# A change to a kernel

A Trainium2 kernel in raw Bass. Each change is traced through the code before it is run; then its result is given, and at the end why.

## The inputs

From the reference program:

~~~python
D_MODEL = 1024
BATCH = 1
SEQ = 512
DEPTH = 1
CHUNK = 64
Q_BLOCK = 128
EPS = 1e-6
POOL_WIDTH = D_MODEL // 4
POOL_WINDOWS = (2, 4, 8, 16)
POOL_GROUPS = len(POOL_WINDOWS)
POOL_GROUP = POOL_WIDTH // POOL_GROUPS
GLA_WIDTH = D_MODEL // 4
GLA_HEADS = 4
GLA_HEAD_DIM = GLA_WIDTH // GLA_HEADS
GLA_GATE_RANK = 16
GLA_TAU = 16.0
FOX_WIDTH = D_MODEL - POOL_WIDTH - GLA_WIDTH
FOX_HEAD_DIM = 64
FOX_HEADS = FOX_WIDTH // FOX_HEAD_DIM
D_FF = ((-(-8 * D_MODEL // 3)) + 255) // 256 * 256
IN_SIZES = (POOL_WIDTH,
            GLA_WIDTH, GLA_WIDTH, GLA_WIDTH, GLA_WIDTH,
            GLA_GATE_RANK,
            FOX_WIDTH, FOX_WIDTH, FOX_WIDTH,
            FOX_HEADS)
IN_WIDTH = sum(IN_SIZES)
MLA_HEADS = 8
MLA_NOPE = 64
MLA_ROPE = 32
MLA_V = 64
MLA_Q_RANK = 384
MLA_KV_RANK = 256
ROPE_BASE = 10000.0
MLA_WIDTH = MLA_HEADS * MLA_V
DSA_HEADS = 8
DSA_HEAD_DIM = 64
DSA_WIDTH = DSA_HEADS * DSA_HEAD_DIM
IDX_HEADS = 8
IDX_DIM = 32
TOPK_MAX = 256
REL_BUCKETS = 32
def setup_inputs(seed=0):
    out = dict(first_inputs(seed))
    for name, value in second_inputs(seed + 1).items():
        if name != "x":
            out[name + "_2"] = value
    return out
def setup_inputs(seed=0):
    import zlib
    import numpy as np
    out = dict(_drawn_inputs(seed))
    spreads = {}
    factors = {'ln1': 3.177,
     'b_a': 3.667,
     'gla_gn': 7.651,
     'ln2': 3.874,
     'norm_g_2': 4.293,
     'g_q_lat_2': 8.0,
     'g_kv_lat_2': 8.0}
    for name, (base, spread) in spreads.items():
        noise = np.random.default_rng([zlib.crc32(name.encode()), seed]).standard_normal(out[name].shape)
        drawn = base * np.exp(spread * noise) if base else spread * noise
        out[name] = __import__('jax').numpy.asarray(drawn.astype(out[name].dtype))
    for name, factor in factors.items():
        out[name] = (out[name] * factor).astype(out[name].dtype)
    return out
~~~

## The kernel

This version passes the check below. Parts that the changes do not touch are left out, as marked.

~~~python
from contextlib import ExitStack
import numpy as np
import concourse.bass as bass
from concourse import mybir
from concourse.alu_op_type import AluOpType as ALU
F32 = mybir.dt.float32
F32R = mybir.dt.float32r
BF16 = mybir.dt.bfloat16
ACT = mybir.ActivationFunctionType
AX = mybir.AxisListType.X
D = 1024
T = 512
# ... lines 13 to 21 stand in the diff
BIG = 1.0e30
GONE = -3.0e38
REL = 640
NST, NW = 3, 4
RANKS = 3
LN_EXP = "natural_log_exp_and_others"
OFF = {1: 0, 2: 256, 3: 640}
O_POOL, O_GQ, O_GK, O_GV, O_GG, O_GA = 0, 256, 512, 768, 1024, 1280
O_FQ, O_FK, O_FV, O_FF = 1296, 1808, 2320, 2832
P_QL, P_CKV, P_KR, P_ZA = 0, 384, 640, 672
P_QB, P_KB, P_VB, P_ZB = 1184, 1696, 2208, 2720
P_QI, P_KI, P_WI, P_GA, P_GB = 3232, 3488, 3520, 3528, 4552
VEC = {}
_at = 0
for _name, _n in (("ln1", 8), ("ln2", 8), ("ln_f", 8), ("norm_g_2", 8), ("final_g_2", 8),
                  ("pool_scale", 2), ("b_a", 2), ("gla_gn", 2), ("g_q_lat_2", 3),
                  ("g_kv_lat_2", 2), ("b_f", 1)):
    VEC[_name] = (_at, _n)
    _at += _n
NVEC = _at
class Signal:
    def __init__(self, sem, by=1):
        self.sem, self.by, self.n, self.total, self.value = sem, by, 0, 0, {}
    def tick(self, *names):
        self.n += self.by
        for name in names:
            self.value[name] = self.n
        return self.sem, self.by
    def __call__(self, name=None):
        return self, name
    def start_over(self):
        self.total, self.n = self.n, 0
class Queue:
    def __init__(self, e, counting=False):
        self.e, self.counting, self.passed = e, counting, {}
    def wait_ge(self, *points):
        if self.counting:
            return
        need = {}
        for point in points:
            if point is None:
                continue
            signal, name = point
            value = signal.total if name is None else signal.value[name]
            if value > max(self.passed.get(id(signal), 0), need.get(id(signal), (0, 0))[1]):
                need[id(signal)] = signal, value
        for key, (signal, value) in need.items():
            self.passed[key] = value
            self.e.wait_ge(signal.sem, value)
# ... lines 71 to 90 left out
def weave(main, side, per):
# ... lines 92 to 94 left out
    for n, _ in enumerate(main):
        due += rates[min(n, len(rates) - 1)]
        while live and due >= 1:
            due -= 1
            got = next(side, "end")
# ... lines 100 to 110 left out
def cols(c0, n=128):
    return tuple(range(c0, c0 + n))
# ... lines 113 to 119 left out
def build(nc, wall, xT, vecs, wa, wp, relb, cf, cph, coh, cb, scratch, outT):
    plan = []
    ctx = ExitStack()
    with ctx:
        KB = 1024
        place = {"at": 16896}
        def at(name, shape, dt, off):
            return nc.alloc_sbuf_tensor_at(name, shape, dt, offset=off)
        def fixed(name, shape, dt=F32):
            size = int(np.prod(shape[1:])) * (2 if dt == BF16 else 4)
            t = at(name, shape, dt, place["at"])
            place["at"] += (size + 31) // 32 * 32
            return t
        X = fixed("X", [128, NK, T])
        HH = fixed("HH", [128, NK, T], F32R)
        HL = fixed("HL", [128, NK, T], F32R)
# ... lines 136 to 139 left out
        RT_at = place["at"]
        RT = fixed("RT", [128, T])
        bias_2 = at("bias_2", [128, 384], F32, RT_at)
        f_rows = at("f_rows", [24, T], F32, RT_at)
# ... lines 144 to 149 left out
        Rf_at = place["at"]
        Rf = fixed("Rf", [128, T])
        rtok = fixed("rtok", [128, 24])
        SS = at("SS", [128, 6, 512], F32, place["at"])
        acc0 = fixed("acc0", [128, T])
        acc1_at = place["at"]
        acc = [acc0, fixed("acc1", [128, T])]
        sq_at = [place["at"], place["at"] + 4 * T]
        sqb = [fixed("sq0", [128, T]), fixed("sq1", [128, T])]
        tmp_at = place["at"]
        tmpb = [fixed("tmp0", [128, T]), fixed("tmp1", [128, T])]
        tmp_r = [at(f"tmp{i}_r", [128, T], F32R, tmp_at + 4 * T * i) for i in range(2)]
# ... lines 162 to 165 left out
        w_sm = at("w_sm", [128, NK, 32], F32, acc1_at + KB)
        rbs = fixed("rbs", [32, 8])
        wa_sb = at("wa_sb", [128, 256], F32, Rf_at)
        wp_sb = at("wp_sb", [128, 2, 128], F32, Rf_at + KB)
        gmask = at("gmask", [128, 128], F32, acc1_at)
        gones = at("gones", [128, 128], F32, acc1_at + 512)
        R = (place["at"] + 511) // 512 * 512
        assert R + 94 * KB <= 229368, R + 94 * KB - 229368
        def sub(name, shape, dt, off):
            return at(name, shape, dt, R + int(off * KB))
# ... lines 176 to 213 left out
        NB = ("A11", "A12", "A22", "s1", "s2", "s3", "s4")
# ... lines 215 to 217 left out
        GA = sub("GA", [128, 6, 2, T], F32R, 70)
# ... lines 219 to 221 left out
        c_p, c_u2 = at("c_p", [128, 256], F32, Rf_at), at("c_u2", [128, 256], F32, Rf_at + KB)
        c_u3 = at("c_u3", [128, 256], F32, RT_at)
# ... lines 224 to 237 left out
        sq0, sq1 = (at(f"sq{i}_late", [128, T], F32R, o) for i, o in enumerate(sq_at))
# ... lines 239 to 279 left out
        w_hi, w_low_v, w_low_g = signal("w_hi"), signal("w_low_v"), signal("w_low_g")
        fill = signal("fill")
        hi, low = signal("hi"), signal("low")
        square, square_v, total_v, total_g = signal("square"), signal("square_v"), signal("total_v"), signal("total_g")
        dense, sums = signal("dense"), signal("sums")
# ... lines 285 to 297 left out
        gate_up, gate_up_g, merge = signal("gate_up"), signal("gate_up_g"), signal("merge")
        norm2_v, norm2_g, norm2_a = signal("norm2_v"), signal("norm2_g"), signal("norm2_a")
# ... lines 300 to 315 left out
        slots = {"next": 0, "user": [None] * (2 * NW)}
        NUP = NU - 2 * (NPAIR - OLD_PAIRS)
        block_at, managed, line_up = {}, set(), []
        count = {"tile": 0, "split": 0, "unit": 0}
        now = {"low": w_low_v, "due": 0.0, "per": 0.0, "product": None, "ahead": NST}
# ... lines 321 to 325 left out
        def slot(n, user):
            if slots["next"] % (2 * NW) + n > 2 * NW:
                slots["next"] += 1
            at_s = slots["next"] % (2 * NW)
            slots["next"] += n
# ... lines 331 to 333 left out
        def split():
            u = count["split"]
            if u < NUP:
                count["split"] += 1
                unit_low[u] = now["low"] if now["low"] != "dma" else w_low_d[u % NW]
                line_until(("unit", u))
                do("split", u=u, ahead=now["ahead"], before=before_of[u])
# ... lines 341 to 344 left out
                return
            while item not in block_at and (item[0] != "unit" or item[1] not in unit_at):
                got = line_up.pop(0)
                if got[0] == "unit":
                    unit_at[got[1]], before_of[got[1]] = slot(2, got)
                else:
                    block_at[got] = slot(1, ("block", got))
        def tile(what):
            t = count["tile"]
            count["tile"] += 1
            plan.append(what)
            while count["split"] <= min(t // UT + 2, NUP - 1) and count["split"] not in managed:
                split()
            return t
        def step_behind():
            for work in (first, behind):
                while work:
                    got = next(work[0], "end")
                    if got == "end":
                        work.pop(0)
                    elif got == "not yet":
                        break
                    else:
                        return
        def go_behind():
            now["due"] = now["due"] + now["per"] if first or behind else 0.0
            while now["due"] >= 1 and (first or behind):
                now["due"] -= 1
                step_behind()
        HALVES = {"h1": (HH, HL), "h2": (HH, HL), "h3": (HH, HL), "mix": (MH, ML), "lk": (LKH, LKL), "lq": (LQH, LQL),
# ... lines 375 to 383 stand in the diff
            c = max(c for c in range(5) if CHUNKS[c] <= j)
            return f"gu{c}", j - CHUNKS[c]
        def product(name, mat, k0, column, x, n, out, x0=0, ring=None):
            ring = ring or d_ring
            i, b, free = ring.take()
            part = []
            for k in range(n):
                while (x, x0 + k) not in known:
                    yield "not yet"
                part.append((tile((mat, k0 + k, column)), k))
                if k % 2 == 1 or k == n - 1:
                    do("mm", name=name, tiles=part, n=n, x=x, x0=x0, b=b, free=free)
                    part = []
                    if k < n - 1:
                        go_behind()
                        yield
            now["product"] = name
            ring.give(i, out(b))
            yield
        def even():
            if count["tile"] % 2:
                t = tile((None, 0, ()))
                if t % UT == UT - 1:
                    unit_end[t // UT] = now["product"]
        def product_tok(name, mat, column, x, out):
            even()
            tiles = []
            for k in range(NK):
                tiles.append((tile((mat, k, column[:128])), k))
                tile((mat, k, column[128:]))
            for tb in range(4):
# ... lines 415 to 421 left out
                now["product"] = (name, tb)
# ... lines 423 to 451 left out
        for c in range(NK):
            do("halve_x", c=c)
            known.add(("h1", c))
            if c < 2:
                do("split_first", half=c)
                if c == 0:
                    unit_low[0], count["split"] = w_low_v, 1
                    unit_at[0], _ = slot(2, ("unit", 0))
            elif c in (2, 4):
                split()
# ... lines 462 to 542 left out
        def gla_pairs():
            first, second = gla_pair(0), gla_pair(1)
            for step in range(4):
                next(first)
# ... lines 547 to 550 left out
            for _ in range(3):
                next(first)
                yield
            for _ in first:
                next(second)
# ... lines 556 to 576 left out
        def pool_out():
            for j in range(2):
# ... lines 579 to 582 left out
                tmp_ring.give(m, low(("mix", j)))
# ... lines 584 to 588 left out
        def attention(pairs, p_ring, pt_ring):
# ... lines 590 to 613 left out
            def step_d():
                s = to_d.pop(0)
                if s["a"] == "fox":
                    do("take_y", t1=None, free1=None, **{n: s[n] for n in ("u", "a", "p_no", "y", "z")})
                    y_ring.give(s["y_i"], low((s["to"], s["to_n"])))
                else:
# ... lines 620 to 622 left out
                    tmp_ring.give(j, low((s["to"], s["to_n"])))
# ... lines 624 to 709 left out
        next(gen)
# ... lines 711 to 720 left out
        def beside_gla():
            yield from product("gk1", "w_in", 0, cols(O_GK + 128), "h1", NK, scaled("gk1", g_k[:, 1, :], 1.0, norm=n1))
            yield from gla_query(1)
            now["low"] = w_low_g
# ... lines 725 to 729 left out
        now["per"] = 1.0
# ... lines 731 to 747 left out
        def wo_rest(m):
            def out(b):
                do("add_x", name=("wo", m, 1), m=m, b=b)
                add_square(("n2", m), total_v, X[:, m, :], None, out_v(("wo", m, 1)))
                halve_next("h2", m, dense(hold_h1))
# ... lines 753 to 757 left out
        def fox_side():
# ... lines 759 to 769 left out
            now["low"] = w_low_v
        now["per"] = 2.0
# ... lines 772 to 776 left out
        now["per"] = 0.0
# ... lines 778 to 787 left out
        def gate_out(j):
            def out(b):
                do("ffn_gate", jj=j, b=b)
                return out_v(("gate", j))
            return out
        def up_out(j):
            def out(b):
                do("ffn_up", jj=j, b=b)
                known.add(chunk_of(j))
                return out_v(("up", j))
            return out
        def halves_normed():
# ... lines 800 to 802 left out
            for what in ("s1", "s3", "s2", "s4"):
                do("norm2", what=what)
                yield
            for name in ("A11", "s1", "A22", "s2", "s4", "A12", "s3"):
                do("norm2", what="halves", name=name)
                yield
        def make(g, name):
            line_until((g, name))
            do("w_block", g=g, name=name, before=block_at[g, name][1])
            follower = {"B22": "T1", "T2": "T3"}.get(name)
            if follower:
                do("b_add", g=g, name=follower, after=name)
        def seven(g, name, x, b, start, *waits):
            do("mm_seven", g=g, name=name, x=x, b=b, start=start, waits=waits)
        def corner_of(g, name, b, p):
            do("corner", g=g, name=name, b=b, p=p)
        open_of = {}
        def group_at(g, period, at):
            if not OLD_PAIRS <= g < NPAIR:
                return
            o = open_of.setdefault(g, {})
            x = (period, at)
            if x == (-2, 6):
                do("b_load", g=g, name="B22")
            elif x == (-1, 0):
                do("b_load", g=g, name="B11")
            elif x == (-1, 2):
                make(g, "B22")
            elif x == (-1, 3):
                do("b_load", g=g, name="B21")
            elif x == (-1, 4):
                make(g, "B11")
# ... lines 835 to 845 stand in the diff
                make(g, "B21")
                seven(g, "T1", "s1", o["z"][:, 256:512], True)
            elif x == (0, 4):
                seven(g, "T2", "s2", o["y"][:, 0:256], False, partial((g, "p")))
            elif x == (0, 5):
                do("partial", g=g, name="u2", b=o["y"], dst=c_u2)
                make(g, "T4")
                o["wi"], o["w"], free = t_ring.take()
                seven(g, "B21", "A12", o["w"][:, 0:256], True, free)
            elif x == (0, 6):
                make(g, "T3")
                corner_of(g, "C11", o["w"], c_p)
                t_ring.give(o["wi"], corner((g, "C11")))
            elif x == (1, 0):
                seven(g, "T3", "s3", o["y"][:, 0:256], False, partial((g, "u2")))
            elif x == (1, 1):
                do("partial", g=g, name="u3", b=o["y"], dst=c_u3)
                y_ring.give(o["yi"], partial((g, "u3")))
                corner_of(g, "C22", o["z"], c_u3)
            elif x == (1, 2):
                seven(g, "T4", "A22", o["z"][:, 256:512], False, corner((g, "C22")))
            elif x == (1, 3):
                corner_of(g, "C21", o["z"], c_u2)
                s_ring.give(o["zi"], corner((g, "C21")))
# ... lines 870 to 884 stand in the diff
                do("add_x", name=("down", m, 4), m=m, b=b)
                i, sq, free = sq_ring.take()
                do("square_wide", m=m, s=sq, free=free)
                sq_ring.give(i, total_g(("n3", m)))
                add_square(("n3f", m), total_g, X[:, m, :], None, out_v(("down", m, 4)))
                halve_next("h3", m, dense(("down", 7, 3)))
                return out_v(("down", m, 4))
            return out
        nh = halves_normed()
        def down(c):
            n = CHUNKS[c + 1] - CHUNKS[c]
            for m in range(8):
                yield from product(("down", m, c), "w_down", CHUNKS[c], cols(128 * m), f"gu{c}", n,
                                   down_rest(m) if c == 4 else add_x(("down", m, c), m))
        assert count["tile"] % UT == 0
        at_unit = count["tile"] // UT + 2 * OLD_PAIRS
        unit_of = {OLD_PAIRS + n: at_unit + i for i, n in enumerate(WITH_UNIT)}
        managed.update(at_unit + i for i in range(len(WITH_UNIT) + 1))
        line_up.append((OLD_PAIRS, "B11"))
        for g in range(OLD_PAIRS, NPAIR + 1):
            for of, name in ((g - 1, "T3"), (g, "B22"), (g - 1, "T4"), (g, "T1"), (g, "T2"), (g, "B21"), (g + 1, "B11")):
                if OLD_PAIRS <= of < NPAIR:
                    line_up.append((of, name))
                if g == NPAIR and name == "T3":
# ... lines 909 to 915 stand in the diff
            up_gen = product(("up", j), "w_gu", 0, cols(DFF + j * 128), "h2", NK, up_out(j))
            if j == 0:
                for _ in range(3):
                    next(gate_gen)
                ffn_norm(lambda: (next(up_gen), next(up_gen)))
                next(up_gen)
                left -= 6
                nh = halves_normed()
            for gen in (gate_gen, up_gen):
                for _ in gen:
                    left -= 1
                    if left == 7:
# ... lines 928 to 943 stand in the diff
                step(g, 8)
                next(downs)
                next(downs)
                next(downs)
            else:
                step(g, 7)
                step(g, 8)
        last = NPAIR - 1
        assert not line_up, line_up
        group_at(last, 1, 0)
        next(downs)
        group_at(last, 1, 1)
        group_at(last, 1, 2)
        next(downs)
# ... lines 958 to 973 stand in the diff
            norm("n3f", acc[0], total_g(("n3f", 7)), Rf, D)
            token_norm("n3t", "n3", Rb, 0)
        n3 = norm_a("n3")
        do("rel_in")
        e_ring = Ring([bank[6], bank[7], bank[0], bank[1]])
        e_ring.free = y_ring.free + d_ring.free
        later = []
        def put_off(name, out):
            def late(b):
                later.append(lambda: out(b))
                return out_v(name)
            return late
        run(product("is", "w_in_2", 0, cols(P_KI, 32) + cols(P_WI, 8) + (-1,) * 24 + cols(P_KR, 32)
                    + cols(P_KR + 16, 16) + cols(P_KR, 16), "h3", NK,
                    put_off("is", scaled("is", i_s[:, :], 1.0, norm=n3)), ring=e_ring))
        gen = product("qi0", "w_in_2", 0, cols(P_QI), "h3", NK,
                      put_off("qi0", scaled("qi0", i_q[:, 0, :], 32.0 ** -0.5, norm=n3)), ring=e_ring)
        next(gen)
        norm3()
        run(gen)
        run(product("qi1", "w_in_2", 0, cols(P_QI + 128), "h3", NK,
                    put_off("qi1", scaled("qi1", i_q[:, 1, :], 32.0 ** -0.5, norm=n3)), ring=e_ring))
        for out in later:
            out()
        y_ring.free, d_ring.free = e_ring.free[0:2], e_ring.free[2:4]
        d_ring.n = y_ring.n = 0
        def bias_rows():
            for c in range(2):
                i, b, free = t_ring.take()
                do("bias_row", c=c, b=b, free=free)
# ... lines 1004 to 1013 left out
        now["per"] = 0.0
# ... lines 1015 to 1032 left out
        def lat_out(c, x, name, line):
            def out(b):
# ... lines 1035 to 1039 left out
                def low_part():
                    do("latent_low", c=c, x=x, t=t)
                    tmp_ring.give(m, low((x, c)))
# ... lines 1043 to 1131 left out
        now["low"] = w_low_g
        side = chain(latents(), mla_v(), mla_products(0))
        for _ in range(9):
            next(side)
# ... lines 1136 to 1150 left out
        def dsa_v():
            for c2 in range(2):
                def out(b, tb, c2=c2):
                    do("out_tok", name=f"bv{c2}", tb=tb, dst=b_v[:, tb, c2 * 256:c2 * 256 + 256], b=b,
                       scale=rtok[:, tb:tb + 1], norm=norm_v("n3t"), free=[dense("uq7")])
# ... lines 1156 to 1268 left out
        now["per"] = 0.0
        now["ahead"] = NST - 1
        side = mla_side()
        for _ in range(3):
            next(side)
# ... lines 1274 to 1278 left out
        now["low"] = w_low_v
        gt_ring, mt_ring = Ring(g_late), Ring(zb)
        for m in range(8):
# ... lines 1282 to 1286 left out
            mt_ring.give(q[0], low(("mg", m)))
# ... lines 1288 to 1301 left out
        last = [d_ring.take() for _ in range(2)]
        norms = [t_ring.take() for _ in range(2)]
        squares = [sq_ring.take() for _ in range(2)]
        do("last_mm", h=0, tiles=tiles, b=last[0][1], free=last[0][2])
        do("last_sums", b=[n[1] for n in norms], free=[n[2] for n in norms])
        do("last_add", h=0, b=last[0][1], sq=squares[0][1], free=squares[0][2])
        do("weigh", m=6)
        do("last_mm", h=1, tiles=tiles[:4], b=last[1][1], free=last[1][2])
        do("last_sum", h=0, b=norms[0][1], sq=squares[0][1])
        do("last_mm", h=1, tiles=tiles[4:], b=last[1][1], free=None)
        do("last_scale", h=0, ms=[0], b=norms[0][1])
        do("last_scale_g", h=0, ms=[4, 5, 6])
        do("last_add", h=1, b=last[1][1], sq=squares[1][1], free=squares[1][2])
# ... lines 1315 to 1328 left out
        for g in range(OLD_PAIRS, NPAIR):
# ... lines 1330 to 1332 left out
        def used(user):
# ... lines 1334 to 1336 left out
            return product_end(u) if kind == "block" else dense(unit_end.get(u, ("unit", u)))
        def partial_free(g, name):
            if g == OLD_PAIRS:
                return []
            return [corner((g - 1, {"p": "C11", "u2": "C21", "u3": "C22"}[name]))]
        def wall_block(g, name):
            u, c = {"B11": (0, 0), "B22": (0, 512), "B12": (1, 0), "B21": (1, 512)}[name]
            return wall[NUP + 2 * (g - OLD_PAIRS) + u, :, c:c + 512]
        def place_of(g, name):
            return {"B11": 2, "T3": 2, "B21": 4}.get(name, 0) + g % 2
# ... lines 1347 to 1354 left out
        def sync_program(q):
            e = q.e
            loads = [1]
            def load(u):
                while loads[0] <= min(u, NUP - 1):
                    n = loads[0]
                    loads[0] += 1
                    if n >= NST:
                        back = n - NST
                        q.wait_ge(w_hi(back) if unit_low[back] is w_low_d[back % NW] else split_low(back))
                    e.dma_start(WS[:, n % NST, :], wall[n]).then_inc(*w_in[n % NST].tick(n))
            for kind, s in steps:
# ... lines 1367 to 1386 left out
                elif kind == "b_load":
                    g, name = s["g"], s["name"]
                    i = place_of(g, name)
                    if g - 2 < OLD_PAIRS:
# ... lines 1391 to 1396 left out
                elif kind == "split" or kind == "split_first" and s["half"]:
                    load(s.get("u", 0) + s.get("ahead", NST))
# ... lines 1399 to 1432 left out
                elif kind == "rel_in":
                    q.wait_ge(dense(("down", 7, 4)))
# ... lines 1435 to 1463 left out
                elif kind == "bias_in":
# ... lines 1465 to 1467 left out
                    q.wait_ge(s["free"], copies_out[hd](), dense("uq7"))
# ... lines 1469 to 1474 left out
        def tensor_program(q):
# ... lines 1476 to 1481 left out
            for kind, s in steps:
# ... lines 1483 to 1486 left out
                elif kind == "mm":
                    b, n = s["b"], s["n"]
                    for t, k in s["tiles"]:
# ... lines 1490 to 1492 left out
                        q.wait_ge(s["free"] if k == 0 else None, split_low(t // UT), low((s["x"], at_k)))
# ... lines 1494 to 1497 left out
                        if ends:
                            m.then_inc(*dense.tick(*ends))
                elif kind == "mm_seven":
# ... lines 1501 to 1503 left out
                    q.wait_ge(*s["waits"], block_low((g, name)), low(("n2", s["x"])))
# ... lines 1505 to 1511 left out
                elif kind == "mm_firsts":
                    k = s["k"]
                    for t, b in zip(s["tiles"], s["b"]):
                        q.wait_ge(hi(("h1", k)), w_hi("first" if t < 4 else t // UT))
                        e.matmul(b[:, :], weights(t)[0], HH[:, k, :], start=k == 0, stop=False)
                    for t, b in zip(s["tiles"], s["b"]):
                        q.wait_ge(low(("h1", k)))
                        e.matmul(b[:, :], weights(t)[0], HL[:, k, :], start=False, stop=False)
                    for name, t, b in zip(s["names"], s["tiles"], s["b"]):
                        q.wait_ge(w_low_v("first") if t < 4 else split_low(t // UT))
                        m = e.matmul(b[:, :], weights(t)[1], HH[:, k, :], start=False, stop=k == NK - 1)
                        ends = unit_ends([t], 1) + ([name] if k == NK - 1 else [])
                        if ends:
                            m.then_inc(*dense.tick(*ends))
                elif kind == "mm_ranks":
# ... lines 1527 to 1530 left out
                    m.then_inc(*dense.tick("sm", ("unit", RANKS)))
# ... lines 1532 to 1534 left out
                elif kind == "mm_tok":
                    xh, xl = HALVES[s["x"]]
                    b, cs = s["b"], slice(s["tb"] * 128, s["tb"] * 128 + 128)
                    for t, k in s["tiles"]:
                        wh, wl = weights(t, 256)
                        q.wait_ge(s["free"] if k == 0 else None, split_low(t // UT), low((s["x"], k)))
# ... lines 1541 to 1543 left out
                        if k == NK - 1:
                            ends = unit_ends([t0 for t0, _ in s["every"]], 2) if s["tb"] == 3 else []
                            m.then_inc(*dense.tick((s["name"], s["tb"]), *ends))
                elif kind == "mm_av":
                    cs = slice(s["tb"] * 128, s["tb"] * 128 + 128)
                    for t, c2, k in s["tiles"]:
                        wh, wl = weights(t, 256)
                        b = s["b"][:, 256 * c2:256 * c2 + 256]
                        q.wait_ge(s["free"], split_low(t // UT), low(("lk", k)))
# ... lines 1553 to 1556 left out
                    m.then_inc(*dense.tick(("av", s["tb"]), *ends))
# ... lines 1558 to 1676 left out
                elif kind == "last_mm":
                    cs, b = halves[s["h"]], s["b"][:, 0:256]
                    for t, k in s["tiles"]:
                        wh, wl = weights(t)
                        q.wait_ge(s["free"] if k == 0 else None, split_low(t // UT), low(("mg", k)))
# ... lines 1682 to 1687 left out
                        if ends:
                            m.then_inc(*dense.tick(*ends))
# ... lines 1690 to 1697 left out
        def scalar_program(q):
            e = q.e
            for kind, s in steps:
# ... lines 1701 to 1703 left out
                elif kind == "split" and s["u"] != RANKS:
# ... lines 1705 to 1715 left out
                elif kind == "halve_x":
                    c = s["c"]
                    q.wait_ge(x_in[c](), vecs_in())
                    e.activation(HH[:, c, :], X[:, c, :], ACT.Copy, scale=vec("ln1", c)).then_inc(*hi.tick(("h1", c)))
# ... lines 1720 to 1726 left out
                elif kind == "norm":
                    name, r = s["name"], s["r"]
                    q.wait_ge(sums(name), fill("eps"), corner((NPAIR - 1, "C21")) if name == "n3" else None)
# ... lines 1730 to 1736 left out
                elif kind == "out_tok":
                    q.wait_ge(dense((s["name"], s["tb"])), s["norm"], *(s["free"] or []))
# ... lines 1739 to 1777 left out
                elif kind == "gla_qe":
                    q.wait_ge(gla_v(("last", s["hp"])))
# ... lines 1780 to 1837 left out
                elif kind == "halve_next":
                    m = s["m"]
                    scale = vec("ln2", m) if s["what"] == "h2" else rtok[:, 8 + m:9 + m]
                    x_name = ("wo", m, 1) if s["what"] == "h2" else ("down", m, 4)
                    q.wait_ge(out_v(x_name), s["free"], None if s["what"] == "h2" else norm_v("gain"))
                    e.activation(HH[:, m, :], X[:, m, :], ACT.Copy, scale=scale).then_inc(*hi.tick((s["what"], m)))
                elif kind == "w_block":
                    g, name = s["g"], s["name"]
                    at_s, i = block_at[g, name][0], place_of(g, name)
                    ready = block_in[i] if name[0] == "B" else block_sum[i] if name in ("T1", "T3") else block_add
                    q.wait_ge(ready((g, name)), *(used(x) for x in s["before"]))
                    e.activation(block_of(WH, at_s), SS[:, i, :], ACT.Copy).then_inc(*block_hi.tick((g, name)))
                elif kind == "partial":
                    g, name = s["g"], s["name"]
                    q.wait_ge(product_end((g, {"p": "B11", "u2": "T2", "u3": "T3"}[name])),
                              *partial_free(g, name))
                    e.activation(s["dst"][:, :], s["b"][:, 0:256], ACT.Copy, scale=-1.0 if name == "u3" else 1.0).then_inc(
                        *partial.tick((g, name)))
                elif kind == "norm2" and s["what"] == "halves":
                    name = s["name"]
                    if name[0] == "A":
                        q.wait_ge(norm2_v(("n", 3 if name == "A11" else 7)))
                    else:
                        q.wait_ge(norm2_v(name) if name in ("s1", "s2") else norm2_g(name))
                    e.activation(NH[name][0][:, :, :].rearrange("p a n -> p (a n)"),
                                 NF[:, NF_at[name]:NF_at[name] + 1024], ACT.Copy,
                                 scale=-1.0 if name == "A22" else 1.0).then_inc(*norm2_a.tick(name))
                elif kind == "ffn_gate":
                    jj = s["jj"]
                    q.wait_ge(out_v(("gate", jj)), silu(("ffn", jj - 2)) if jj >= 2 else None)
                    e.activation(fs[jj % 2][:, :], fg[jj % 2][:, :], ACT.Tanh).then_inc(*tanh.tick(("ffn", jj)))
                elif kind == "seven_tanh":
                    g = s["g"]
                    q.wait_ge(corner((g, "C21")), silu(("ffn", g - 2)))
                    e.activation(fs[g % 2][:, :], fg[g % 2][:, :], ACT.Tanh, scale=0.5).then_inc(*tanh.tick(("ffn", g)))
# ... lines 1873 to 1883 stand in the diff
                    q.wait_ge(row_p(c))
                    e.activation(brow[:, 320 * c:320 * c + 320], s["b"][0:8, 0:320], ACT.Copy).then_inc(*row_a.tick(c))
                elif kind == "bstack_high":
                    i, hl, what, st = s["i"], s["hl"], s["what"], b_st[min(s["p"], 2)]
                    hd, r = 2 * s["p"] + hl, slice(64 * hl, 64 * hl + 64)
                    q.wait_ge(out_v(f"{what}b{s['p']}"), s["free"], dense("uq7"))
                    if what == "q":
                        e.activation(b_s1[i][r, :], st[0][r, :], ACT.Copy).then_inc(*bstack_a.tick((what, hd)))
                    else:
                        e.activation(b_m1[i][r, :], st[1][r, :], ACT.Copy).then_inc(*bstack_a.tick((what, hd)))
                elif kind == "index_keys":
                    q.wait_ge(out_v("is"))
                    e.activation(i_kk[0:32, :], i_s[0:32, :], ACT.Copy).then_inc(*istack_a.tick("k"))
                    e.activation(i_kk[32:64, :], i_s[0:32, :], ACT.Copy).then_inc(*istack_a.tick("k2"))
                elif kind == "index_stack":
                    j = s["j"]
                    q.wait_ge(out_v(f"qi{j}"))
                    e.activation(i_qh[:, j, :], i_q[:, j, :], ACT.Copy).then_inc(*istack_a.tick(("q", j)))
                elif kind == "index_weights":
                    q.wait_ge(idx_p("w"))
                    e.activation(wi[:, :, :].rearrange("p a b -> p (a b)"), s["b"][:, 0:32], ACT.Copy,
                                 scale=8.0 ** -0.5).then_inc(*idx_a.tick("w"))
                elif kind == "index":
                    n, key = 128 * (s["i"] + 1), (s["i"], s["hd"])
                    q.wait_ge(idx_p(key), s["free_t"])
                    e.activation(s["t"][:, 0:n], s["b"][:, 0:n], ACT.Relu).then_inc(*idx_a.tick(key))
                elif kind == "latent_high":
                    c, x = s["c"], s["x"]
                    q.wait_ge(out_v(s["name"]))
                    e.activation(HALVES[x][0][:, c, :], s["t"][:, :], ACT.Copy,
# ... lines 1914 to 1946 left out
        def vector_program(q):
            e = q.e
            for kind, s in steps:
                if kind == "split":
                    u = s["u"]
                    if u == RANKS:
# ... lines 1953 to 1955 left out
                        e.tensor_tensor(w_sm[:, :, :], staged, ln1, ALU.mult).then_inc(*w_low_v.tick(u))
                    elif unit_low[u] is w_low_v:
                        q.wait_ge(w_hi(u))
                        e.tensor_tensor(unit_span(WL, u), WS[:, u % NST, :], f32(unit_span(WH, u)),
                                        ALU.subtract).then_inc(*w_low_v.tick(u))
                elif kind == "split_first":
                    cs = slice(512 * s["half"], 512 * s["half"] + 512)
                    q.wait_ge(w_hi(0 if s["half"] else "first"))
                    e.tensor_tensor(WL[:, 0, cs], WS[:, 0, cs], f32(WH[:, 0, cs]), ALU.subtract).then_inc(
                        *w_low_v.tick(0 if s["half"] else "first"))
                elif kind == "halve_x":
                    c = s["c"]
                    q.wait_ge(hi(("h1", c)))
                    e.scalar_tensor_tensor(HL[:, c, :], X[:, c, :], vec("ln1", c), f32(HH[:, c, :]), ALU.mult,
                                           ALU.subtract).then_inc(*low.tick(("h1", c)))
# ... lines 1971 to 1990 left out
                elif kind == "square_wide":
                    m = s["m"]
                    q.wait_ge(out_v(("down", m, 4)), norm_v("wide"), s["free"])
                    e.scalar_tensor_tensor(s["s"][:, :], X[:, m, :], rtok[:, 16 + m:17 + m], X[:, m, :], ALU.mult,
                                           ALU.mult).then_inc(*square_v.tick(m))
                elif kind == "scaled":
                    q.wait_ge(dense(s["name"]), s["norm"], *(s["free"] or []))
# ... lines 1998 to 2062 left out
                elif kind == "gla_qe":
# ... lines 2064 to 2068 left out
                    e.tensor_tensor(s["t4"][:, :].rearrange("p (n c) -> p n c", c=64),
                                    bc[:, :, 63:64].broadcast_to([128, 8, 64]), bc, ALU.subtract).then_inc(
                        *gla_v.tick(("last", hp)))
# ... lines 2072 to 2110 left out
                elif kind == "gla_out":
# ... lines 2112 to 2116 left out
                    e.tensor_tensor(ML[:, 2 + hp, :], o, f32(MH[:, 2 + hp, :]), ALU.subtract).then_inc(
                        *low.tick(("mix", 2 + hp)))
# ... lines 2119 to 2129 left out
                elif kind == "pool_out":
                    j = s["j"]
                    q.wait_ge(hi(("mix", j)), rows_in())
                    e.tensor_tensor(ML[:, j, :], s["t1"][:, :], f32(MH[:, j, :]), ALU.subtract).then_inc(
                        *low.tick(("mix", j)))
# ... lines 2135 to 2157 left out
                elif kind == "take_y":
                    p, t1 = s["p_no"], s["t1"]
                    if s["a"] == "fox":
                        q.wait_ge(hi(("mix", 4 + p)))
                        e.tensor_tensor(ML[:, 4 + p, :], s["y"][:, :], f32(MH[:, 4 + p, :]), ALU.subtract).then_inc(
                            *low.tick(("mix", 4 + p)))
                    else:
# ... lines 2165 to 2168 left out
                        e.tensor_tensor(to_l[:, p, :], t1[:, :], f32(to_h[:, p, :]), ALU.subtract).then_inc(
                            *low.tick(key))
                elif kind == "add_x":
                    m = s["m"]
                    q.wait_ge(dense(s["name"]), last_v(("x", m)) if s["name"][0] == "out" else None)
                    e.tensor_tensor(X[:, m, :], X[:, m, :], s["b"][:, :], ALU.add).then_inc(*out_v.tick(s["name"]))
                elif kind == "halve_next":
# ... lines 2176 to 2178 left out
                    e.scalar_tensor_tensor(HL[:, m, :], X[:, m, :], scale, f32(HH[:, m, :]), ALU.mult,
                                           ALU.subtract).then_inc(*low.tick((s["what"], m)))
                elif kind == "w_block":
                    g, name = s["g"], s["name"]
                    at_s, i = block_at[g, name][0], place_of(g, name)
                    if name in ("T2", "T4"):
                        term, prior = {"T2": ("B11", "T1"), "T4": ("B21", "T2")}[name]
# ... lines 2186 to 2191 left out
                elif kind == "corner":
                    g, name, b = s["g"], s["name"], s["b"]
                    if name == "C11":
                        q.wait_ge(product_end((g, "B21")), partial((g, "p")),
                                  gate_up(g - 2) if g - 2 >= OLD_PAIRS else gate_up_g(g - 2))
# ... lines 2197 to 2201 left out
                    else:
                        q.wait_ge(product_end((g, "T3")), partial((g, "u3")),
                                  hi(chunk_of(g - 2)), low(chunk_of(g - 2)))
# ... lines 2205 to 2214 left out
                elif kind == "seven_mult":
                    g = s["g"]
                    q.wait_ge(silu(("ffn", g)), corner((g, "C22")))
                    e.tensor_tensor(fa[g % 2][:, :], fa[g % 2][:, :], fg[g % 2][:, :], ALU.mult).then_inc(*gate_up.tick(g))
                elif kind == "seven_low":
# ... lines 2220 to 2222 left out
                    e.scalar_tensor_tensor(gl, fa[g % 2][:, :], 0.5, f32(gh), ALU.mult, ALU.subtract).then_inc(
                        *low.tick(chunk_of(g)))
                elif kind == "norm2" and s["what"] == "n":
# ... lines 2226 to 2230 left out
                    e.scalar_tensor_tensor(dst, X[:, k, :].rearrange("p (h n) -> p h n", h=2), vec("ln2", k),
                                           Rb[:, :].rearrange("p (h n) -> p h n", h=2), ALU.mult, ALU.mult).then_inc(
                        *norm2_v.tick(("n", k)))
                elif kind == "norm2" and s["what"] in ("s1", "s2"):
                    what = s["what"]
                    o, p, r = (NF[:, NF_at[n]:NF_at[n] + 1024] for n in (what, *{"s1": ("A21", "A11"), "s2": ("s1", "A22")}[what]))
                    q.wait_ge(norm2_v(("n", 7)) if what == "s1" else norm2_v("s1"))
                    e.tensor_tensor(o, p, r, ALU.subtract).then_inc(*norm2_v.tick(what))
                elif kind == "norm2" and s["what"] == "halves":
                    name = s["name"]
                    q.wait_ge(norm2_a(name), {"A11": norm2_v("s1"), "A12": norm2_g("s4"), "s2": norm2_g("s4"),
                                              "s1": norm2_v("s2"), "A22": norm2_g("s3")}.get(name),
                              norm2_v("s2") if name == "A22" else None)
                    e.scalar_tensor_tensor(NH[name][1][:, :, :].rearrange("p a n -> p (a n)"),
                                           NF[:, NF_at[name]:NF_at[name] + 1024], -1.0 if name == "A22" else 1.0,
                                           f32(NH[name][0][:, :, :].rearrange("p a n -> p (a n)")),
                                           ALU.mult, ALU.subtract).then_inc(*low.tick(("n2", name)))
                elif kind == "ffn_gate":
                    jj = s["jj"]
                    g = fg[jj % 2]
                    q.wait_ge(dense(("gate", jj)), norm_a("n2"), gate_up_g(jj - 2) if jj >= 2 else None)
                    e.scalar_tensor_tensor(g[:, :], s["b"][:, :], 0.5, Rb[:, :], ALU.mult, ALU.mult).then_inc(
                        *out_v.tick(("gate", jj)))
                    q.wait_ge(tanh(("ffn", jj)))
                    e.scalar_tensor_tensor(g[:, :], fs[jj % 2][:, :], 1.0, g[:, :], ALU.add, ALU.mult).then_inc(
                        *silu.tick(("ffn", jj)))
                elif kind == "ffn_up":
                    jj = s["jj"]
                    a = fa[jj % 2]
                    gh, gl = half_of(*chunk_of(jj))
                    q.wait_ge(dense(("up", jj)), low(chunk_of(jj - 2)) if jj >= 2 else None)
                    e.tensor_tensor(a[:, :], s["b"][:, :], Rb[:, :], ALU.mult).then_inc(*out_v.tick(("up", jj)))
                    q.wait_ge(hi(chunk_of(jj)))
                    e.tensor_tensor(gl, a[:, :], f32(gh), ALU.subtract).then_inc(*low.tick(chunk_of(jj)))
# ... lines 2265 to 2273 left out
                elif kind == "bstack_low":
                    i, hl, what, st = s["i"], s["hl"], s["what"], b_st[min(s["p"], 2)]
                    hd, r, o = 2 * s["p"] + hl, slice(64 * hl, 64 * hl + 64), slice(64 - 64 * hl, 128 - 64 * hl)
                    q.wait_ge(bstack_a((what, hd)), s["free"], dense("uq7"))
# ... lines 2278 to 2327 left out
                elif kind == "latent":
                    q.wait_ge(dense(s["name"]), n3, s["free"])
                    e.tensor_tensor(s["t"][:, :], s["b"][:, :], Rb[:, :], ALU.mult).then_inc(*out_v.tick(s["name"]))
                elif kind == "latent_low":
# ... lines 2332 to 2334 left out
                    e.scalar_tensor_tensor(xl[:, c, :], s["t"][:, :], vec("g_kv_lat_2" if x == "lk" else "g_q_lat_2", c),
                                           f32(xh[:, c, :]), ALU.mult, ALU.subtract).then_inc(*low.tick((x, c)))
# ... lines 2337 to 2339 left out
                elif kind == "mla_k":
                    r = slice(64 * s["hl"], 64 * s["hl"] + 64)
                    q.wait_ge(dense(f"uk{s['p']}"), norm_a("lk"), s["free"])
                    e.tensor_tensor(s["dst"][0:64, :], s["b"][r, :], RK[r, :], ALU.mult).then_inc(*out_v.tick(s["name"]))
                elif kind == "mla_q":
                    q.wait_ge(dense(s["name"]), norm_v("lq"), s["free"])
                    e.scalar_tensor_tensor(s["dst"][:, :], s["b"][:, :], 96.0 ** -0.5, RQ[:, :], ALU.mult,
                                           ALU.mult).then_inc(*out_v.tick(s["name"]))
                elif kind == "merge_gate":
                    q.wait_ge(dense(s["name"]), s["free"])
                    e.scalar_tensor_tensor(s["g"][:, :], s["b"][:, :], 0.5, Rb[:, :], ALU.mult, ALU.mult).then_inc(
                        *out_v.tick(s["name"]))
                elif kind == "merge_y":
                    q.wait_ge(dense(s["name"]), tanh(s["gate"]), s["free"])
                    e.scalar_tensor_tensor(s["q"][:, :], s["g"][:, :], 1.0, s["b"][:, :], ALU.add, ALU.mult).then_inc(
                        *out_v.tick(s["name"]))
                elif kind == "merge":
                    m = s["m"]
                    q.wait_ge(hi(("mg", m)))
                    e.scalar_tensor_tensor(MGL[:, m, :], s["q"][:, :], 0.5, f32(MGH[:, m, :]), ALU.mult,
                                           ALU.subtract).then_inc(*low.tick(("mg", m)))
# ... lines 2361 to 2363 left out
                elif kind == "last_add":
                    h = s["h"]
                    q.wait_ge(dense(("out", 7, h)), last_v(("x", 7)))
# ... lines 2367 to 2374 left out
        def gpsimd_program(q):
# ... lines 2376 to 2380 left out
            for kind, s in steps:
# ... lines 2382 to 2398 left out
                elif kind == "split":
# ... lines 2400 to 2420 left out
                elif kind == "pool_sums":
# ... lines 2422 to 2425 left out
                    for step in range(4):
                        dst = p_a[step % 2]
                        own = slice(step // 2, 2)
                        for c in range(2):
                            cs, back = slice(16 + 256 * c, 272 + 256 * c), slice(16 + 256 * c - w, 272 + 256 * c - w)
                            q.wait_ge(before[0], out_v("pu1"), pool_g(("sum", step - 1)) if step else pool_g(("zero", 2)))
                            e.tensor_tensor(dst[:, own, cs], src[:, own, cs], src[:, own, back], ALU.add).then_inc(
# ... lines 2433 to 2444 left out
                elif kind == "b_add":
                    g, name = s["g"], s["name"]
                    i = place_of(g, name)
                    q.wait_ge(block_low((g, "B22")) if name == "T1" else block_low((g, "B11")),
                              block_add((g, "T2")) if name == "T3" else None)
                    e.dma_start(SS[:, i, :], wall_block(g, "B12"), accum_op=ALU.add).then_inc(*block_sum[i].tick((g, name)))
                elif kind == "norm2" and s["what"] in ("s3", "s4"):
                    what = s["what"]
                    for c in range(4):
                        o, p, r = (NF[:, NF_at[n] + 256 * c:NF_at[n] + 256 * c + 256]
                                   for n in (what, *{"s3": ("A22", "A21"), "s4": ("A12", "s2")}[what]))
                        q.wait_ge(before[0], norm2_v(("n", 7)) if what == "s3" else norm2_v("s2"))
                        e.tensor_tensor(o, p, r, ALU.subtract if what == "s3" else ALU.add).then_inc(
                            *tick(norm2_g, what if c == 3 else (what, c)))
                elif kind == "ffn_up":
                    jj = s["jj"]
                    a = fa[jj % 2]
                    q.wait_ge(before[0], out_v(("up", jj)), silu(("ffn", jj)))
                    e.tensor_tensor(a[:, :], a[:, :], fg[jj % 2][:, :], ALU.mult).then_inc(*tick(gate_up_g, jj))
# ... lines 2464 to 2541 left out
def kernel(**inputs):
# ... lines 2543 to 2577 left out
    for name, (at, n) in VEC.items():
        g = a[name].reshape(-1)
        if name == "b_f":
            v[32:40, at] = g
        else:
            v[:, at:at + n] = g.reshape(n, 128).T
# ... lines 2584 to 2595 left out
~~~

## The check

Each version is built for the chip and then run in the instruction-level simulator with its race detector on. The run must end, and the outputs must be finite and agree with the reference within bounds. A version can fail by a data race, a semaphore race, a deadlock, NaN or inf, wrong values, a read of memory that it has not written, or a refusal by the build. The simulator fills memory that was never written with NaN and refuses most reads of bytes that still belong to an earlier tile.

## Change 1, to the kernel above

~~~diff
--- before.py
+++ after.py
@@ -13,9 +13,9 @@
 NK = D // 128
 DFF = 2816
 NPAIR = DFF // 128
-OLD_PAIRS = 4
-CHUNKS = (0, 4, 8, 12, 16, 22)
-WITH_UNIT = (0, 1, 2, 3, 4, 5, 6, 7, 8, 9, 10, 11, 12, 14, 16)
+OLD_PAIRS = 6
+CHUNKS = (0, 6, 10, 14, 16, 22)
+WITH_UNIT = tuple(range(15))
 EPS = 1e-6
 UT = 8
 NTILES = 1296
@@ -375,9 +375,10 @@
                   "ya": (YAH, YAL), "yb": (YBH, YBL), "mg": (MGH, MGL)}
         def half_of(x, k):
             if x[:2] == "gu":
-                if int(x[2:]) % 2:
-                    return HH[:, k, :], HL[:, k, :]
-                return GA[:, k, 0, :], GA[:, k, 1, :]
+                if x in ("gu0", "gu4"):
+                    return GA[:, k, 0, :], GA[:, k, 1, :]
+                k = k + 4 if x == "gu2" else k
+                return HH[:, k, :], HL[:, k, :]
             xh, xl = HALVES[x]
             return xh[:, k, :], xl[:, k, :]
         def chunk_of(j):
@@ -835,11 +836,12 @@
             elif x == (-1, 6):
                 o["yi"], o["y"], free = y_ring.take()
                 seven(g, "B11", "A11", o["y"][:, 0:256], True, free)
+            elif x == (-1, 8):
+                make(g, "T1")
             elif x == (0, 0):
                 do("partial", g=g, name="p", b=o["y"], dst=c_p)
-                make(g, "T1")
+                make(g, "T2")
             elif x == (0, 1):
-                make(g, "T2")
                 o["zi"], o["z"], free = s_ring.take()
                 seven(g, "B22", "s4", o["z"][:, 0:256], True, free)
             elif x == (0, 3):
@@ -870,15 +872,15 @@
                 do("seven_tanh", g=g)
             elif x == (1, 4):
                 do("seven_silu", g=g)
-            elif x == (1, 6):
+            elif x == (1, 5):
                 do("seven_mult", g=g)
-            elif x == (1, 7):
+            elif x == ((2, 0) if g == CHUNKS[3] else (1, 6)):
                 do("seven_hi", g=g)
-            elif x == (1, 8):
+            elif x == ((2, 1) if g == CHUNKS[3] else (1, 7)):
                 do("seven_low", g=g)
                 known.add(chunk_of(g))
         def step(g, at):
-            for back in (2, 1, 0, -1) if at in (0, 1, 2, 4) else (2, 0, 1, -1):
+            for back in (-1, 0, 1, -2) if at == 1 else (2, 1, 0, -1, -2):
                 group_at(g + back, -back, at)
         def down_rest(m):
             def out(b):
@@ -909,7 +911,6 @@
                     line_up.append(("unit", at_unit + len(WITH_UNIT)))
             if g in unit_of:
                 line_up.append(("unit", unit_of[g]))
-        now["low"] = "dma"
         left = 8 * OLD_PAIRS
         for j in range(OLD_PAIRS):
             gate_gen = product(("gate", j), "w_gu", 0, cols(j * 128), "h2", NK, gate_out(j))
@@ -928,16 +929,18 @@
                         group_at(OLD_PAIRS, -2, 6)
                     if left < 7:
                         step(OLD_PAIRS - 1, 6 - left)
-                    next(nh, None)
+                    if j:
+                        next(nh, None)
         assert left == 0, left
         run(nh)
         now["low"] = w_low_v
+        group_at(OLD_PAIRS, -1, 8)
         downs = chain(*(down(c) for c in range(5)))
         for g in range(OLD_PAIRS, NPAIR):
             for at in range(7):
+                if at == 2 and (g in unit_of or g == NPAIR - 1):
+                    split()
                 step(g, at)
-                if at == 4 and (g in unit_of or g == NPAIR - 1):
-                    split()
             if g in unit_of:
                 step(g, 7)
                 next(downs)
@@ -958,16 +961,18 @@
         group_at(last, 1, 3)
         group_at(last, 1, 4)
         next(downs)
+        group_at(last, 1, 5)
         group_at(last, 1, 6)
+        next(downs)
         group_at(last, 1, 7)
-        next(downs)
-        group_at(last, 1, 8)
         assert count["tile"] == UT * (at_unit + len(WITH_UNIT) + 1)
         do("gain_product")
         do("load_ln")
         sq_ring.free = [block_low((last, "T4"))] * 2
         tmp_ring.free = [block_low((last, "T4"))] * 2
+        now["low"] = "dma"
         run(downs)
+        now["low"] = w_low_v
         def norm3():
             norm("n3", acc[1], total_g(("n3", 7)), Rb, D, 1)
         def norm_first():
@@ -1873,11 +1878,11 @@
                 elif kind == "seven_hi":
                     g = s["g"]
                     c = int(chunk_of(g)[0][2:])
-                    q.wait_ge(gate_up(g), dense(("down", 7, c - 2) if c > 1 else ("up", OLD_PAIRS - 1)))
+                    q.wait_ge(gate_up(g), dense(("down", 7, {3: 1, 4: 0}[c]) if c > 2 else ("up", OLD_PAIRS - 1)))
                     e.activation(half_of(*chunk_of(g))[0], fa[g % 2][:, :], ACT.Copy, scale=0.5).then_inc(*hi.tick(chunk_of(g)))
                 elif kind == "ffn_up":
                     jj = s["jj"]
-                    q.wait_ge(gate_up_g(jj))
+                    q.wait_ge(gate_up_g(jj), norm2_v("s1") if jj > 3 else None, norm2_g("s3") if jj > 3 else None)
                     e.activation(half_of(*chunk_of(jj))[0], fa[jj % 2][:, :], ACT.Copy).then_inc(*hi.tick(chunk_of(jj)))
                 elif kind == "bias_row":
                     c = s["c"]
~~~

### Trace

1. The hunks in order:
 - Constants: `OLD_PAIRS` 4→6, `CHUNKS` (0,6,10,14,16,22), `WITH_UNIT` 0..14.
 - `half_of`: gu0 and gu4 go to `GA`, gu1 and gu3 to `HH/HL` from 0, gu2 to `HH/HL` from 4.
 - `group_at`: T1 at (-1,8), T2 at (0,0).
 - `seven_mult` at (1,5), hi/low at (1,6)/(1,7), or (2,0)/(2,1) for pair 14. `step` gains period 2 and a new order.
 - `"dma"` lows move from the old pairs to `run(downs)`.
 - `nh` advances only when `j` is nonzero; `group_at(OLD_PAIRS, -1, 8)` is added.
 - `split()` moves from after step 4 to before step 2. The tail is reordered.
 - The ACT waits of `seven_hi` and `ffn_up` change.

2. Shapes. gu0 and gu4 each have 6 entries and `GA` is [128,6,2,T]. gu1 has 4 (HH 0..3), gu2 has 4 (HH 4..7), gu3 has 2 (HH 0..1). All are inside. `GA` takes 6·2·512·4 = 24 KiB from R+70, ending at R+94, the asserted limit. Nothing grows.

3. Who still reads HH when the new chunks land? gu1 and gu2 overwrite h2, whose last PE reader is ("up",5); for c ≤ 2 the wait is `("up", OLD_PAIRS - 1)`, that name. gu3 overwrites gu1, read by down chunk 1: `{3: 1}` waits ("down",7,1). gu4 overwrites gu0: `{4: 0}` waits ("down",7,0). h3 overwrites gu2 and gu3 behind `dense(("down", 7, 3))`, and the Trainium skill states that matmuls complete in program order, so chunk 2 is covered too. Closed.

4. Is ("down",7,1) issued before ACT waits on it? A product of n tiles yields n/2 times. Chunk 0: 3·8 = 24; chunk 1: 16; chunk 2: 16; chunk 3: 8. Each g in 6..20 does four `next(downs)`. Chunk 0 ends with g=11, chunk 1 with g=15 (the 40th). Pair 14's `seven_hi` sits at (2,0), loop g=16, just after. At (1,6) it would have come in loop 15, before the product had finished; the special case avoids that. Pair 15's hi comes at g=16 step 6. Closed.

5. Does a "not yet" waste a call? Chunk 1 starts at g=12 and needs pairs 6..9, known by g=10. Chunk 2 starts at g=16 and needs 10..13, known by g=14. Chunk 3 starts at g=20 and needs 14 and 15, known at g=16. Chunk 4 needs pair 21, known at tail (1,7), before `run(downs)`. None wasted.

6. Tile assertion: 15·4 = 60 calls in the loop and 4 in the tail make 64, ending chunk 3. Two tiles each is 128 tiles, 16 units. The assertion wants `at_unit + 15 + 1`. `at_unit` adds 2·6 = 12 units, and six pairs use 96 tiles, 12 units. `managed` has 16 entries, and `split()` runs for 15 g's plus g=21. Equal.

7. `left`: 48. At j=0 six are subtracted and two products remain, leaving 40. The last seven values 6..0 give `step(5, 0..6)`, which reaches pair 6 in period -1 and pair 7 at (-2,6). The added call makes T1 of pair 6. T2 follows at (0,0). No trip is missed.

8. Slot ring of 8. Line order per pair: T3(G-1), B22(G), T4(G-1), T1(G), T2(G), B21(G), B11(G+1), unit(G), which is 9 slots. T1(G+1), made at G step 8, replaces T2(G), multiplied at step 4. T2(G+1) at G+1 step 0 replaces B21(G), step 5. B21(G+1) at step 3 replaces B11(G+1), multiplied at G step 6. unit(G), before step 2, replaces the second half of unit(G-1) and T3(G-1), multiplied at step 0. All are issued earlier.

9. When the unit would start at slot 7, one slot is skipped and distances shrink. unit(G) then replaces T3(G-1) and B22(G), multiplied at steps 0 and 1, before the moved split. T1(G+1) replaces B21(G), and T2(G+1) replaces B11(G+1), both earlier. B22(G+1), made at step 2, can replace T1(G), multiplied at step 3. Can ACT block PE there? PE must pass T4(G-1), needing `corner((g, "C22"))`, which needs `partial` u3 on ACT at step 1, before B22. T1(G)'s halves were made at step 8 of the previous loop. No cycle. Without a skip B22(G+1) waits on T4(G-1), later in step 2, with the same dependencies.

10. For g=21 the line is T3(21), unit, T4(21). The unit replaces the second half of unit(20) and T3(20), or T3(20) and B22(21) with a skip: done by step 1. Closed.

11. `fa`/`fg` reuse. C22 of pair 16 overwrites `fa[0]` in loop 17 step 1, waiting hi and low of pair 14; both were issued in loop 16. C11(G) waits `gate_up(g-2)`, issued at (1,5) in the loop before. For pairs 6 and 7 the `gate_up_g` branch covers 4 and 5. At step 1 the new order puts u3 and C22 of G-1 ahead of B22(G); z of G is another ring take, and y was given by then. Step 6's reordering only puts B11(G+1) before T3 and C11. Closed.

12. GA[4] and GA[5] are now written at j=4 and 5. Do the norm buffers `NF` still live there? Their addresses are left out. If lines 800-802 yield once per chunk, `nh` has 8+4+7 = 19 steps; 8 fall in j=1, 8 in j=2, 3 in j=3, so all are in the plan before `ffn_up` 4. ACT's write waits `gate_up_g(4)`, which waits `out_v(("up",4))` from DVE, after every low half in DVE's queue, strict FIFO by the Trainium skill. The added waits on `norm2_v("s1")` and `norm2_g("s3")` name the two readers of A21. ACT's own half reads are covered too, since each low half on DVE waited `norm2_a(name)`.

13. Do later NF writes hit GA[0..3], written by `ffn_up` 0..3? NF now starts only at j=1. The previous schedule also wrote GA[0..3] during j=0..3 with NF steps interleaved: 19 of 32 steps reached into j=2, so old NF writes followed GA[0] too. The addresses stay hidden; the printed lines show no overlap. X is changed by DVE only in downs, whose adds wait `dense` of a product issued behind the first `mm_seven`, which waited a low half made after the n steps.

14. `"dma"` lows: units split in `run(downs)` use `w_low_d[u % NW]`. `load` handles both kinds by `unit_low[back]`. Unit u+4 reuses the slots of u, so it waits for u's product, which waited u's low; two increments of one semaphore do not overlap. gpsimd's part is left out.

15. Weighing: no fault found. The riskiest access is the HH[0] write of pair 14 over gu1, closed by the wait on ("down",7,1) with 40 calls exactly exhausted. Next is GA[5] over the norm buffers, closed by the two new waits and DVE order. The residue is hidden addresses. The forecast is that it passes.

Verdict before the run: it passes the check (chance of passing: 83 in 100).

### Result

The version passed the check. It also gave the right result on a Trainium2 chip.

## Why change 1 passed

A near version deadlocked:

~~~text
DeadlockException: Deadlock detected!
simulate(): machine quiescent with 42 timeline(s) still parked — deadlock:
  core 0 I-1604: parked on SemWait { wait: SyncWait { sync_type: semaphore, id: 147, ant_name: Some("dense"), wait_mode: sem_ge_imm, wait_value: Some(108), wait_reg: None }, receive_overhead_ns: 8 }
  core 0 I-3782: parked on SemWait { wait: SyncWait { sync_type: semaphore, id: 208, ant_name: Some("partial"), wait_mode: sem_ge_imm, wait_value: Some(31), wait_reg: None }, receive_overhead_ns: 11 }
[cut]
~~~

From that version to this one:

~~~diff
--- before.py
+++ after.py
@@ -1879,5 +1879,5 @@
                     g = s["g"]
                     c = int(chunk_of(g)[0][2:])
-                    q.wait_ge(gate_up(g), dense({3: ("down", 7, 4), 4: ("down", 7, 0)}.get(c, ("up", OLD_PAIRS - 1))))
+                    q.wait_ge(gate_up(g), dense(("down", 7, {3: 1, 4: 0}[c]) if c > 2 else ("up", OLD_PAIRS - 1)))
                     e.activation(half_of(*chunk_of(g))[0], fa[g % 2][:, :], ACT.Copy, scale=0.5).then_inc(*hi.tick(chunk_of(g)))
                 elif kind == "ffn_up":
~~~

The riskiest place is pair 14's `seven_hi`. It writes `HH` entry 0 (gu3) over gu1 from Activation's in-order queue. The wait `dense(("down", 7, {3: 1, 4: 0}[c]) if c > 2 ...)` names chunk 1's last product, the last reader of gu1. Chunks 0 and 1 take 24 + 16 = 40 calls of `next(downs)`, four per pair from 6 to 15. The product is therefore issued at the end of loop 15, and the hi comes at (2, 0) in loop 16.

The near version differs only for c = 3: it waits for `("down", 7, 4)`. That product needs the low halves of pairs 16 to 21, which need Activation work queued behind this wait.

The message fits. Partials number 2 in loop 6, 27 in loops 7 to 15, and 1 for pair 16's `p` before the hi, 30 in all. The 31st is pair 15's `u3`, queued behind the hi. I-3782, parked on `partial` 31, is likely the C22 corner on Vector. I-1604, parked on `dense` 108, is likely the hi itself, since left-out lines prevent counting that value.

The rule comes from the code and the skill's strict FIFO for ScalarE: a wait must not depend on work behind it in the same queue.

The trace in hindsight. The forecast was right. Steps 3 and 4 decided it: step 3 finds the reader of gu1, and step 4 counts 40 calls and places the hi after them, the very wait whose other form hangs.

Step 13 is false where it says "19 of 32 steps reached into j=2". Before the change j=0 gave 2 calls after `left -= 6` and the other three gave 8 each, 26 in all. The first 18 end j=2, so the 19th fell in j=3. The closure of GA[4] and GA[5] in step 12 does not use this.

Steps 12 and 13 rested on left-out addresses and step 14 on a left-out gpsimd part. The pass and the correct chip run settle those doubts for this version.

To carry over. When a buffer is re-homed and its overwrite waits for a later reader, check that the awaited product is the old data's last reader and that nothing it needs sits behind the wait on the same in-order queue, counting generator calls to place both.
